# A change to a kernel

A Trainium2 kernel in Tile. Each change is traced through the code before it is run; then its result is given, and at the end why.

## The inputs

From the reference program:

~~~python
D_MODEL = 1024
BATCH = 1
SEQ = 512
DEPTH = 1
HEAD_DIM = 64
BLOCK = 128
EPS = 1e-6
NEG_INF = -1e30
SWA_Q_HEADS = 8
SWA_KV_HEADS = 2
SWA_WINDOW = 128
DIL_PATTERNS = ((128, 1), (512, 4), (2048, 16))
N_DIL = 3
DIL_HEADS = 4
SSM_GROUP = 16
SSM_GROUPS = 32
SSM_WIDTH = SSM_GROUP * SSM_GROUPS
SSM_STATE = 64
DT_MIN = 1e-3
DT_MAX = 1e-1
N_BRANCH = 3
FFN_DIM = 2816
CONV_WIDTH = 3
A_Q = SWA_Q_HEADS * HEAD_DIM
A_KV = SWA_KV_HEADS * HEAD_DIM
B_Q = N_DIL * DIL_HEADS * HEAD_DIM
B_KV = DIL_HEADS * HEAD_DIM
GATE_W = N_BRANCH * D_MODEL
IN_SPLITS = (A_Q, A_KV, A_KV, B_Q, B_KV, B_KV, SSM_WIDTH, GATE_W)
IN_WIDTH = A_Q + 2 * A_KV + B_Q + 2 * B_KV + SSM_WIDTH + GATE_W
kernel_name = "hybrid_swa_dilated_s5_gated_block"
~~~

The reference program's inputs, by name, type and shape:

~~~text
x: float32 [1, 512, 1024]
norm_mix: float32 [1, 1024]
w_in: float32 [1, 1024, 5632]
attn_sinks: float32 [1, 8]
ssm_lambda_re: float32 [1, 32, 64]
ssm_lambda_im: float32 [1, 32, 64]
ssm_log_dt: float32 [1, 32]
ssm_b_re: float32 [1, 32, 64, 16]
ssm_b_im: float32 [1, 32, 64, 16]
ssm_c_re: float32 [1, 32, 16, 64]
ssm_c_im: float32 [1, 32, 16, 64]
ssm_d: float32 [1, 512]
w_glu: float32 [1, 512, 512]
b_glu: float32 [1, 512]
w_branch_a: float32 [1, 512, 1024]
w_branch_b: float32 [1, 256, 1024]
w_branch_c: float32 [1, 512, 1024]
w_out: float32 [1, 1024, 1024]
norm_ffn: float32 [1, 1024]
w_up: float32 [1, 1024, 5632]
conv_w: float32 [1, 3, 5632]
conv_b: float32 [1, 5632]
w_down: float32 [1, 2816, 1024]
norm_final: float32 [1024]
~~~

## The kernel

This version passes the check below. Parts that the changes do not touch are left out, as marked.

~~~python
import math
from contextlib import ExitStack
import concourse.bass as bass
import concourse.tile as tile
from concourse import mybir
from concourse._compat import with_exitstack
from concourse.masks import make_identity
F32 = mybir.dt.float32
F32R = mybir.dt.float32r
I32 = mybir.dt.int32
AF = mybir.ActivationFunctionType
ALU = mybir.AluOpType
AX = mybir.AxisListType
T = 512
DM = 1024
KD = DM // 128
NT = T // 128
FF = 2816
NF = FF // 128
EPS = 1e-6
NEG = -1e30
SCALE = 0.125
C_QA, C_KA, C_VA, C_QD, C_KD, C_VD, C_U, C_G = 0, 512, 640, 768, 1536, 1792, 2048, 2560
@with_exitstack
def hybrid_block(
    ctx: ExitStack,
    tc: tile.TileContext,
    x, norm_mix, w_in, attn_sinks, lam_re, lam_im, log_dt, b_re, b_im, c_re, c_im, d_skip,
    w_glu, b_glu, w_branch_a, w_branch_b, w_branch_c, w_out, norm_ffn, w_up, conv_w, conv_b,
    w_down, norm_final, out,
):
    nc = tc.nc
    V, S, G, PE, SY = nc.vector, nc.scalar, nc.gpsimd, nc.tensor, nc.sync
    ctx.enter_context(tc.manual_schedule())
    const = ctx.enter_context(tc.tile_pool(name="const", bufs=1))
    st = ctx.enter_context(tc.tile_pool(name="st", bufs=4))
    hp_ = ctx.enter_context(tc.tile_pool(name="hT", bufs=1))
    yp = ctx.enter_context(tc.tile_pool(name="y8k", bufs=3))
    sl = ctx.enter_context(tc.tile_pool(name="sl", bufs=46))
    dr = ctx.enter_context(tc.tile_pool(name="dr", bufs=2, space=bass.MemoryType.DRAM))
    psp = ctx.enter_context(tc.tile_pool(name="psp", bufs=2, space=bass.MemoryType.PSUM))
    PSB = {"mm": 2, "sc": 2, "pt": 2, "o": 2}
    def slot(shape, dt=F32, name="s"):
        return sl.tile(shape, dt, tag="s", name=name)
    def y8(shape, dt=F32, name="y"):
        return yp.tile(shape, dt, tag="y8", name=name)
    def bank(tag, shape=(128, 512), name=None):
        return psp.tile(list(shape), F32, tag=tag, bufs=PSB[tag], name=name or tag)
    def cst(shape, name, dt=F32):
        return const.tile(shape, dt, name=name)
    def copy_act(o, i, scale=None):
        if scale is None:
            S.activation(o, i, AF.Copy)
        else:
            S.activation(o, i, AF.Copy, scale=scale)
    class Chunk:
        def __init__(self, loads, pieces):
            self.loads, self.defs, self.p = loads, pieces, {}
            self.own = pieces[0][2] is not None
        def load(self):
            self.raw = st.tile([128, 2048], F32, tag="raw", bufs=2, name="raw")
            for dst, src in self.loads:
                SY.dma_start(dst(self.raw), src)
        def split(self, i, hi_eng=None, lo_eng=None):
            shape, pairs, mk = self.defs[i]
            hi, lo = (mk or piece)(shape, "whi"), (mk or piece)(shape, "wlo")
            for view, src in pairs:
                r = src(self.raw)
                if hi_eng is None:
                    copy_act(view(hi), r)
                else:
                    hi_eng.tensor_copy(view(hi), r)
                (lo_eng or V).tensor_tensor(view(lo), r, view(hi).bitcast(F32), op=ALU.subtract)
            self.p[i] = (hi, lo)
    def piece(shape, tag):
        return st.tile(shape, F32R, tag=tag, name=tag)
    def full(t):
        return t
    def cols(w, c0):
        def v(r):
            return r[:, :].rearrange("p (k n) -> p k n", n=256)
        c = Chunk([(v, w.rearrange("(k p) n -> p k n", p=128)[:, :, c0:c0 + 256])],
                  [([128, 4, 256], [(lambda t: t[:, :, :], lambda r, i=i: v(r)[:, 4 * i:4 * i + 4, :])], None)
                   for i in range(2)])
        c.get = lambda k, a: tuple(t[:, k % 4, a * 128:a * 128 + 128] for t in c.p[k // 4])
        return c
    def qcols(w, cc):
        def v(r):
            return r[:, :].rearrange("p (k g n) -> p k g n", g=2, n=128)
        def src(r, i, j):
            return v(r)[:, 4 * i:4 * i + 4].rearrange("p k g (j d) -> p k j g d", j=2)[:, :, j, :, :]
        loads = []
        for g in range(2):
            c0 = C_QA + g * 256 + cc * 128
            loads.append((lambda r, g=g: v(r)[:, :, g, :],
                          w.rearrange("(k p) n -> p k n", p=128)[:, :, c0:c0 + 128]))
        c = Chunk(loads, [([128, 4, 2, 2, 64],
                           [(lambda t, j=j: t[:, :, j, :, :], lambda r, i=i, j=j: src(r, i, j)) for j in range(2)],
                           None) for i in range(2)])
        c.get = lambda k, a: tuple(t[:, k % 4, a, :, :].rearrange("p g d -> p (g d)") for t in c.p[k // 4])
        return c
    def rows(nk, n, loads):
        pc = 1024 // nk
        def v(r):
            return r[:, :].rearrange("p (k n) -> p k n", n=n)
        c = Chunk([(lambda r, d=d: d(v(r)), s) for d, s in loads],
                  [([128, nk, pc], [(lambda t: t[:, :, :], lambda r, i=i: v(r)[:, :, i * pc:(i + 1) * pc])], None)
                   for i in range(n // pc)])
        def get(k, a):
            o = a * 128 % pc
            return tuple(t[:, k, o:o + 128] for t in c.p[a * 128 // pc])
        c.get = get
        return c
    def krows(w, k0, nk, c0, mk=None):
        def v(r):
            return r[:, 0:nk * 512].rearrange("p (k n) -> p k n", n=512)
        c = Chunk([(v, w.rearrange("(k p) n -> p k n", p=128)[:, k0:k0 + nk, c0:c0 + 512])],
                  [([128, 2, 512], [(lambda t: t[:, :, :], lambda r, i=i: v(r)[:, 2 * i:2 * i + 2, :])], None)
                   for i in range(nk // 2)] if mk is None else
                  [([128, 1, 512], [(lambda t: t[:, :, :], lambda r, i=i: v(r)[:, i:i + 1, :])], mk)
                   for i in range(nk)])
        n = 2 if mk is None else 1
        c.get = lambda k: tuple(t[:, k % n, :] for t in c.p[k // n])
        return c
    def mm3(ps, w, xh, xl, first, last):
        wh, wl = w
        PE.matmul(ps, wh, xh, start=first, stop=False)
        PE.matmul(ps, wh, xl, start=False, stop=False)
        PE.matmul(ps, wl, xh, start=False, stop=last)
    def mm3m(ps, xh, xl, w, first, last):
        wh, wl = w
        PE.matmul(ps, xh, wh, start=first, stop=False)
        PE.matmul(ps, xh, wl, start=False, stop=False)
        PE.matmul(ps, xl, wh, start=False, stop=last)
    def tile_mm(ps, w, c, nk, act, o=slice(0, T)):
        for k in range(nk):
            xh, xl = act(k)
            mm3(ps[:, o], w.get(k, c), xh[:, o], xl[:, o], k == 0, k == nk - 1)
    units = []
    early = {}
    plan = {}
    def add(chunk, fn):
        units.append((chunk, fn))
        return len(units) - 1
    def before(u, *fns):
        plan.setdefault(u, []).extend(fns)
    def run(first, live):
        order, start, last = [], [], {}
        for u, (c, _) in enumerate(units):
            if id(c) not in last:
                order.append(c)
                start.append(u)
            last[id(c)] = u
        state = {"loaded": 1, "live": live}
        done = [0] * len(order)
        done[0] = len(first.defs)
        def load_to(n):
            while state["loaded"] < min(n, len(order)):
                order[state["loaded"]].load()
                state["loaded"] += 1
        def split_to(ci, n):
            if ci >= len(order):
                return
            c = order[ci]
            while done[ci] < min(n, len(c.defs)):
                if not c.own:
                    if state["live"] == 4:
                        return
                    state["live"] += 1
                c.split(done[ci], None, G if c.own and done[ci] % 2 else V)
                done[ci] += 1
            if done[ci] == len(c.defs):
                load_to(ci + 3)
        load_to(3)
        cur = -1
        for u, (c, fn) in enumerate(units):
            ci = order.index(c)
            cur = max(cur, ci)
            split_to(ci, 99)
            assert done[ci] == len(c.defs)
            if cur + 1 < len(order):
                left = len(order[cur + 1].defs) - done[cur + 1]
                split_to(cur + 1, done[cur + 1] - (-left // (start[cur + 1] - u)))
            for c2, n in early.get(u, []):
                split_to(order.index(c2), n)
            for f in plan.get(u, []):
                f()
            fn()
            if last[id(c)] == u and not c.own:
                state["live"] -= len(c.defs)
    queue = []
    deferring = [False]
    def emit(fn):
        if deferring[0]:
            queue.append(fn)
        else:
            fn()
    def pump(n):
        for _ in range(min(n, len(queue))):
            queue.pop(0)()
    def ts(o, i, s1, op0, s2=None, op1=None):
        if op1 is None:
            emit(lambda: V.tensor_scalar(o, i, s1, None, op0=op0))
        else:
            emit(lambda: V.tensor_scalar(o, i, s1, s2, op0=op0, op1=op1))
        return o
    def stt(o, a, s, b, op0, op1):
        emit(lambda: V.scalar_tensor_tensor(o, a, s, b, op0=op0, op1=op1))
        return o
    def tt(o, a, b, op, eng=None):
        emit(lambda: (eng or V).tensor_tensor(o, a, b, op=op))
        return o
    mhalf = cst([128, 1], "mhalf")
    V.memset(mhalf, -0.5)
    warm = cst([128, 1], "warm")
    S.activation(warm, mhalf, AF.Tanh)
    ident = cst([128, 128], "ident")
    make_identity(nc, ident)
    xa = [y8([128, 2, DM], name=f"x{i}") for i in range(2)]
    def load_x(t):
        SY.dma_start(xa[t // 2][:, t % 2, :], x[0, t * 128:(t + 1) * 128, :])
    load_x(0)
    load_x(1)
    vrow = cst([8, 128], "vrow")
    SY.dma_start(vrow, norm_mix.rearrange("o (k p) -> (o k) p", p=128))
    cu = [cols(w_in[0], C_U + c * 256) for c in range(2)]
    cu[0].load()
    prow = cst([48, 128], "prow")
    lrow = cst([48, 2], "lrow")
    SY.dma_start(prow[0:16, :], lam_re.rearrange("o (q g) p -> (o q) (g p)", g=2))
    SY.dma_start(prow[16:32, :], lam_im.rearrange("o (q g) p -> (o q) (g p)", g=2))
    SY.dma_start(lrow[32:48, :], log_dt.rearrange("o (q g) -> (o q) g", g=2))
    load_x(2)
    load_x(3)
    cu[1].load()
    vrow2 = cst([48, 128], "vrow2")
    drow = cst([48, 32], "drow")
    V.memset(vrow2, 0.0)
    SY.dma_start(vrow2[0:8, :], norm_ffn.rearrange("o (k p) -> (o k) p", p=128))
    SY.dma_start(vrow2[8:12, :], b_glu.rearrange("o (k p) -> (o k) p", p=128))
    SY.dma_start(drow[32:48, :], d_skip.rearrange("o (q c) -> (o q) c", c=32))
    braw = [slot([128, 16, 16], name="braw") for _ in range(2)]
    for tl, src in zip(braw, (b_re, b_im)):
        SY.dma_start(tl, src.rearrange("o (q g) p h -> (o g p) q h", g=2))
    craw = [slot([128, 4, 2, 64], name="craw") for _ in range(2)]
    for tl, src in zip(craw, (c_re, c_im)):
        for d in range(2):
            SY.dma_start(tl[:, :, d, :], src.rearrange("o (a b) h p -> (o b h) a p", b=8))
    sink = cst([128, 8], "sink")
    SY.dma_start(sink, attn_sinks.to_broadcast([128, 8]))
    hT = [hp_.tile([128, KD, T], F32R, tag=n, name=n) for n in ("hTh", "hTl")]
    stat = cst([128, 32], "stat")
    def rstd_of(dst, ss):
        V.tensor_scalar(dst, ss, 1.0 / DM, EPS, op0=ALU.mult, op1=ALU.add)
        G.tensor_tensor(dst, dst, mhalf.to_broadcast(list(dst.shape)), op=ALU.pow)
    def to_hT(pair, xs, gcol, dst, tags, hook=lambda: None):
        for kk in range(KD // 2):
            pb = bank(tags[kk % len(tags)], (128, 2, 256), name="nt")
            for a in range(2):
                for t in range(2):
                    k = 2 * kk + a
                    PE.transpose(pb[:, a, t * 128:(t + 1) * 128], xs[t](k), ident)
            o = slice(pair * 256, pair * 256 + 256)
            for k in (2 * kk, 2 * kk + 1):
                S.activation(dst[0][:, k, o], pb[:, k % 2, :], AF.Copy, scale=gcol[:, k:k + 1])
            for k in (2 * kk, 2 * kk + 1):
                V.scalar_tensor_tensor(dst[1][:, k, o], pb[:, k % 2, :], gcol[:, k:k + 1],
                                       dst[0][:, k, o].bitcast(F32), op0=ALU.mult, op1=ALU.subtract)
                hook()
    vcol = cst([128, 8], "vcol")
    vcol2 = cst([128, 48], "vcol2")
    bglu_h = cst([128, 4], "bglu_h")
    def square1(t):
        junk = st.tile([128, DM], F32, tag="whi", name="junk")
        S.activation(junk, xa[t // 2][:, t % 2, :], AF.Square, accum_out=stat[:, t:t + 1])
    def scale1(t):
        xv = xa[t // 2][:, t % 2, :]
        rstd_of(stat[:, 4 + t:5 + t], stat[:, t:t + 1])
        V.tensor_scalar(xv, xv, stat[:, 4 + t:5 + t], None, op0=ALU.mult)
    def trans1(pair, hook=lambda: None):
        to_hT(pair, [lambda k, i=i: xa[pair][:, i, k * 128:(k + 1) * 128] for i in range(2)], vcol[:, 0:8], hT,
              ("pt", "sc", "pt", "sc"), hook)
    def h_act(k):
        return hT[0][:, k, :], hT[1][:, k, :]
    P0_, P1_ = slice(0, 256), slice(256, 512)
    uT = [None]
    ups = {}
    def u_first(c):
        for a in range(2):
            ups[c, a] = bank("mm" if c == 0 else "o")
            for wl in range(2):
                for k in range(KD):
                    w, (xh, xl) = cu[c].get(k, a), h_act(k)
                    if wl:
                        PE.matmul(ups[c, a][:, P0_], w[1], xh[:, P0_], start=False, stop=k == KD - 1)
                    else:
                        PE.matmul(ups[c, a][:, P0_], w[0], xh[:, P0_], start=k == 0, stop=False)
                        PE.matmul(ups[c, a][:, P0_], w[0], xl[:, P0_], start=False, stop=False)
    def u_second(c):
        if c == 0:
            uT[0] = y8([128, 4, T], name="uT")
        for a in range(2):
            tile_mm(ups[c, a], cu[c], a, KD, h_act, P1_)
            copy_act(uT[0][:, 2 * c + a, :], ups[c, a])
    maskA = cst([128, 256], "maskA")
    maskB = cst([128, 256], "maskB")
# ... lines 307 to 310 left out
    def masks_pool():
        G.memset(maskA, 0.0)
        G.memset(maskB, 0.0)
        for m_, strict in ((maskA, 1), (maskB, 0)):
            G.affine_select(out=m_[:, 128:256], in_=m_[:, 128:256], pattern=[[-1, 128]], base=0,
                            channel_multiplier=1, compare_op=ALU.is_ge, fill=NEG)
            G.affine_select(out=m_[:, 0:128], in_=m_[:, 0:128], pattern=[[1, 128]], base=-strict,
                            channel_multiplier=-1, compare_op=ALU.is_ge, fill=NEG)
    def masks_dve():
        V.tensor_reduce(mod4, ident[:, :].rearrange("p (a b) -> p b a", b=4), axis=AX.X, op=ALU.add)
        V.tensor_scalar(mod4, mod4, -1.0, -NEG, op0=ALU.add, op1=ALU.mult)
        V.tensor_tensor(mask2[:, :].rearrange("p (a b) -> p a b", b=4),
                        maskB[:, 128:256].rearrange("p (a b) -> p a b", b=4),
                        mod4[:, None, :].to_broadcast([128, 32, 4]), op=ALU.min)
        V.tensor_scalar(nsink, sink, -1.0, None, op0=ALU.mult)
        V.tensor_reduce(i32, ident[:, :].rearrange("p (b c) -> p c b", c=32), axis=AX.X, op=ALU.add)
    cnt = [0]
    def tiny(n=16, dt=F32):
        cnt[0] += 1
        return cst([128, n], f"t{cnt[0]}", dt)[:, :]
    MUL, ADD, SUB = ALU.mult, ALU.add, ALU.subtract
    MAGIC = 12582912.0
    ex = [tiny() for _ in range(4)]
    exi = tiny(dt=I32)
    def exact_exp(o, i):
        c, k, r, p = ex
        ts(c, i, -87.0, ALU.max, 88.0, ALU.min)
        ts(k, c, 1.0 / math.log(2.0), MUL, MAGIC, ADD)
        ts(k, k, MAGIC, SUB)
        stt(r, k, -0.693359375, c, MUL, ADD)
        stt(r, k, 2.12194440e-4, r, MUL, ADD)
        ts(p, r, 1.0 / 5040.0, MUL)
        for f in (720.0, 120.0, 24.0, 6.0, 2.0, 1.0):
            stt(p, p, 1.0 / f, r, ADD, MUL)
        ts(exi, k, 127.0, ADD, 8388608.0, MUL)
        return stt(o, p, 1.0, exi.bitcast(F32), ADD, MUL)
    def exact_sincos(sn, cs, th):
        k, r, r2, s = ex
        ts(k, th, 2.0 / math.pi, MUL, MAGIC, ADD)
        ts(k, k, MAGIC, SUB)
        stt(r, k, -1.5703125, th, MUL, ADD)
        stt(r, k, -4.837512969970703125e-4, r, MUL, ADD)
# ... lines 353 to 364 left out
        ts(f, f, MAGIC, ADD)
        ts(f, f, MAGIC, SUB)
        q = stt(tiny(), f, -4.0, k, MUL, ADD)
        e1, e2, e3 = (ts(tiny(), q, float(v), ALU.is_equal) for v in (1, 2, 3))
# ... lines 369 to 380 left out
    def cmul(o, a, b, t, eng=None):
        tt(t[0], a[0], b[0], MUL, eng)
        tt(t[1], a[1], b[1], MUL, eng)
        tt(t[2], a[0], b[1], MUL, eng)
        tt(t[3], a[1], b[0], MUL, eng)
        tt(o[0], t[0], t[1], SUB, eng)
        tt(o[1], t[2], t[3], ADD, eng)
    pcol = cst([128, 48], "pcol")
# ... lines 389 to 391 left out
    def bc(v):
        return v[:, :, None].to_broadcast([128, 16, 16])
    def ssm_cols():
        V.tensor_copy(prow[32:48, :].rearrange("q (g p) -> q g p", g=2),
                      lrow[32:48, :, None].to_broadcast([16, 2, 64]))
        pp = bank("o")
        PE.transpose(pp[:, 0:48], prow, ident[0:48, 0:48])
        V.tensor_copy(pcol, pp[:, 0:48])
    def ssm_cols2():
        pp = bank("pt")
        PE.transpose(pp[:, 0:48], vrow2, ident[0:48, 0:48])
        V.tensor_copy(vcol2, pp[:, 0:48])
        V.tensor_scalar(bglu_h, vcol2[:, 8:12], 0.5, None, op0=ALU.mult)
    def ssm_scalars():
# ... lines 406 to 421 left out
        tmp2 = tt(tiny(), nr, li, MUL)
        tt(fi, fi, tmp2, SUB)
        tt(fi, fi, den, MUL)
        tt(mag4, mag, mag, MUL)
        tt(mag4, mag4, mag4, MUL)
        deferring[0] = False
    def ssm_phase():
        ct = [tiny() for _ in range(4)]
        def csq(a):
            o = (tiny(), tiny())
            cmul(o, a, a, ct, G)
            return o
        pw = [csq(csq((cs, sn)))]
        for _ in range(6):
            pw.append(csq(pw[-1]))
        te, ta = slot([128, 2, 16, 16], name="eb"), slot([128, 2, 16, 8], name="ea")
        tc_ = slot([128, 4, 16, 8], name="esc")
# ... lines 439 to 449 left out
    def ssm_b():
        deferring[0] = True
        W.append(y8([128, 2, 4, 16, 16], name="W"))
        wt.extend(slot([128, 2, 16, 16], name="wt") for _ in range(2))
        cmul([W[0][:, i, 3] for i in range(2)], [b[:, :, :] for b in braw], [bc(fr), bc(fi)],
             [t[:, i] for t in wt for i in range(2)])
        for tau in (2, 1, 0):
            cmul([W[0][:, i, tau] for i in range(2)], [W[0][:, i, tau + 1] for i in range(2)], [bc(ar), bc(ai)],
                 [t[:, i] for t in wt for i in range(2)])
        deferring[0] = False
    def ssm_c():
        v0 = slot([128, 2, 16, 16], name="V0")
        for i in range(2):
# ... lines 463 to 466 left out
            for g in range(2):
                copy_act(v0[64 * g:64 * g + 64, i], pbv[64 * g:64 * g + 64, :, g, :])
        V0.extend(v0[:, i] for i in range(2))
        DI.append(slot([128, 16, 32], name="DI"))
        tt(DI[0], i32[:, None, :].to_broadcast([128, 16, 32]), dcol[:, :, None].to_broadcast([128, 16, 32]), MUL)
        for i in range(2):
            for g in range(2):
                p = slice(64 * g, 64 * g + 64)
                copy_act(V0b[i][p, :, g, :], V0[i][p], scale=None if i == 0 else -1.0)
    def ssm_cpow():
        Vw.append(y8([128, 2, 4, 16, 16], name="Vw"))
        vt = [slot([128, 2, 16, 16], name="vt") for _ in range(2)]
        prev = V0
        for k in range(4):
            nxt = [Vw[0][:, i, k] for i in range(2)]
            cmul(nxt, prev, [bc(ar), bc(ai)], [t[:, i] for t in vt for i in range(2)], G)
            prev = nxt
            if k in (2, 3):
                yield
    INJ, OB, TZ, US, BDs = {}, {}, {}, {}, []
    def expand(dst, src, j, scale=None):
        for g in range(2):
            p = slice(64 * g, 64 * g + 64)
            copy_act(dst[p, :, :, g, :], src[p].rearrange("p k (t j) h -> p t k j h", j=4)[:, :, :, j, :], scale=scale)
    def ssm_bd(j):
        for i in range(2):
            expand(BDs[j % 2][i], W[0][:, i], j)
        US[j] = slot([128, 4, 128], name="us")
        for tau in range(4):
            V.tensor_copy(US[j][32 * tau:32 * tau + 32],
                          uT[0][32 * j:32 * j + 32].rearrange("p t (c a) -> p t c a", a=4)[:, :, :, tau])
    def ssm_inj(j):
        bd = BDs[j % 2]
        INJ[j] = [slot([128, 4, 128], name="inj") for _ in range(2)]
        for i in range(2):
            pb = bank("pt")
            for t in range(4):
                PE.transpose(pb[:, t * 128:(t + 1) * 128],
                             bd[i][:, t].rearrange("p k g h -> p (k g h)"), ident)
            copy_act(INJ[j][i][:, :, :], pb[:, :].rearrange("p (t c) -> p t c", t=4))
        pk = bank("o", (128, 4, 32))
        for t in range(4):
# ... lines 509 to 512 left out
        for ti in range(4):
            for to in range(ti + 1, 4):
                b = 3 - (to - ti)
                copy_act(tz[32 * ti:32 * ti + 32, :, to, :], pk[32 * b:32 * b + 32, :, :])
        for ti in range(4):
            tt(tz[32 * ti:32 * ti + 32, :, ti, :], pk[96:128, :, :],
               DI[0][96:128].rearrange("p (t j) c -> p t j c", j=4)[:, :, j, :], ADD)
    def ssm_ob(j):
        for i in range(2):
            expand(OB[j][i], Vw[0][:, i], j, None if i == 0 else -1.0)
    yS = []
    Es, Xs, A4s = {}, {}, {}
    def ssm_e(j):
        def v(tab):
            return tab.rearrange("p (t j) b -> p t j b", j=4)[:, :, j, :]
        b = [v(t)[:, :, None, :].to_broadcast([128, 4, 8, 16]) for t in eb]
        a = [v(t)[:, :, :, None].to_broadcast([128, 4, 8, 16]) for t in ea]
        E = [slot([128, 4, 8, 16], name="E") for _ in range(2)]
        t0 = slot([128, 4, 8, 16], name="et")
        tt(E[0], b[0], a[0], MUL, G)
        tt(t0, b[1], a[1], MUL, G)
        tt(E[0], E[0], t0, SUB, G)
        tt(E[1], b[0], a[1], MUL, G)
        tt(t0, b[1], a[0], MUL, G)
# ... lines 537 to 541 left out
    def ssm_m1(j):
# ... lines 543 to 545 left out
        for i in range(2):
            pb = bank("sc", (128, 4, 128))
            for t in range(4):
                PE.matmul(pb[:, t, :], inj[i][:, t, :], US[j][:, t, :], start=True, stop=True)
            s.append(pb[:, :, :].rearrange("p t c -> p (t c)"))
        a, b, zr, zi = (slot([128, 512], name="z")[:, :] for _ in range(4))
        tt(zr, s[0], Er, MUL)
# ... lines 553 to 555 left out
        tt(zr, zr, a, ADD, G)
        tt(zi, zi, b, SUB, G)
        a4 = A4s.pop(j)[:, :, :].rearrange("p t c -> p (t c)")
        V.tensor_tensor_scan(a, a4, zr, 0.0, op0=MUL, op1=ADD)
        V.tensor_tensor_scan(b, a4, zi, 0.0, op0=MUL, op1=ADD)
        X = [slot([128, 4, 128], name="X") for _ in range(2)]
        x3 = slot([128, 512], name="xt")[:, :]
        def sh(v):
            return v.rearrange("p (t c) -> p t c", c=128)[:, :, 0:127]
# ... lines 565 to 567 left out
        tt(x3, b, Ei, MUL)
        tt(X[0][:, :, 1:128], sh(zr), sh(x3), SUB, G)
        tt(zi, a, Ei, MUL)
        tt(b, b, Er, MUL)
        tt(X[1][:, :, 1:128], sh(zi), sh(b), ADD, G)
        Xs[j] = X
    def ssm_m2(j):
        if not yS:
            yS.append(y8([128, 4, T], name="yS"))
        X, tz, us, ob = Xs.pop(j), TZ.pop(j), US.pop(j), OB.pop(j)
        py = bank("o", (128, 4, 128))
# ... lines 579 to 583 left out
        for tau in range(4):
# ... lines 585 to 587 left out
            else:
                copy_act(o, py[32 * tau:32 * tau + 32])
    def to_nat(src, name, strided=False):
        pb = bank("pt")
        v = src[:, :].rearrange("p (i r) -> p r i", r=4) if strided else src[:, :].rearrange("p (b i) -> p b i", b=4)
        for b in range(4):
            PE.transpose(pb[:, b * 128:(b + 1) * 128], v[:, b, :], ident)
        o = slot([128, 4, 128], name=name)
        copy_act(o, pb[:, :].rearrange("p (b c) -> p b c", b=4))
        return o
    proj = {}
    def proj_unit(chunk, a, key):
        def fn():
            ps = bank("mm")
            tile_mm(ps, chunk, a, KD, h_act)
            proj[key] = slot([128, T], name="pj")
            copy_act(proj[key], ps)
        return add(chunk, fn)
    ya = []
    VA = []
    def attn_a(i):
# ... lines 609 to 612 left out
        P = {}
# ... lines 614 to 639 left out
        yield
        if not ya:
            ya.extend(y8([128, 4, T], F32R, name=f"ya{n}") for n in range(2))
        po = bank("o")
        for kb in range(nk):
            pTs = []
            for g in range(2):
# ... lines 647 to 649 left out
                pT = slot([128, T], name="pTA")
                copy_act(pT, pb)
                pTs.append(pT)
            yield
            for g in range(2):
# ... lines 655 to 657 left out
        o = slice(i * 128, i * 128 + 128)
        copy_act(ya[0][:, :, o], pov)
        tt(ya[1][:, :, o], pov, ya[0][:, :, o].bitcast(F32), SUB)
        yield
    zh, zl, yc = {}, {}, []
    GC = math.sqrt(2.0 / math.pi)
    def gelu(t):
        y = yS[0][:, t, :]
        a = slot([128, T], name="ge")
        S.activation(a, y, AF.Square, scale=math.sqrt(0.044715))
        stt(a, a, 1.0, y, ADD, MUL)
        yield
        S.activation(a, a, AF.Tanh, scale=GC)
        stt(y, a, 1.0, y, ADD, MUL)
        yield
        zh[t], zl[t] = slot([128, T], F32R, name="zh"), slot([128, T], F32R, name="zl")
        copy_act(zh[t], y)
        tt(zl[t], y, zh[t][:, :].bitcast(F32), SUB)
        yield
    def glu_unit(chunk, t):
        def fn():
            if not yc:
                yc.extend(y8([128, 4, T], F32R, name=f"yc{i}") for i in range(2))
            ps = bank("mm")
            tile_mm(ps, chunk, t, 4, lambda k: (zh[k], zl[k]))
            a = slot([128, T], name="gl")
            S.activation(a, ps, AF.Tanh, bias=bglu_h[:, t:t + 1], scale=0.25)
            stt(a, a, 1.0, yS[0][:, t, :], ADD, MUL)
            copy_act(yc[0][:, t, :], a, scale=0.25)
            stt(yc[1][:, t, :], a, 0.25, yc[0][:, t, :].bitcast(F32), MUL, SUB)
        return add(chunk, fn)
    yb = {}
    VB = {}
    def r4(v):
        return v.rearrange("p (i r) -> p r i", r=4)
    def attn_b(hp):
# ... lines 694 to 725 left out
        d1 = dr.tile([T, 4], F32, tag="d1", name="d1")
        nlp = cst([128, 4, 2, 2], f"nlpB{hp}")
        SQ = G
# ... lines 729 to 762 left out
        ew = cst([128, 3, 8], f"ewB{hp}")
        tt(ew, mn[:, None, :].to_broadcast([128, 3, 8]), nf, SUB)
        S.activation(ew, ew, AF.Exp)
        tt(lf, lf, ew, MUL)
# ... lines 767 to 770 left out
        d2 = dr.tile([T, 2], F32, tag="d2", name="d2")
# ... lines 772 to 786 left out
        for e in range(2):
# ... lines 788 to 790 left out
            pT = slot([128, T], name="pTB")
            copy_act(pT, pb)
            pTs.append(pT)
        for i in range(4):
            for e in range(2):
# ... lines 796 to 803 left out
        for kb in range(2):
            pTs = []
            first = 1 if kb == 0 else 0
            for e in range(2):
# ... lines 808 to 811 left out
                pT = slot([128, T], name="pTB")
                copy_act(pT[:, first * 128:], pb[:, first * 128:])
                pTs.append(pT)
            yield
            for i in range(first, 4):
# ... lines 817 to 819 left out
                              VB[hp][0][:, vb, 64 * e:64 * e + 64], pTs[e][:, i * 128:(i + 1) * 128],
                              start=False, stop=(kb == 1 and i == 3), skip_group_check=True)
        yb[hp] = [slot([128, T], F32R, name="yb") for _ in range(2)]
        copy_act(yb[hp][0], po)
        tt(yb[hp][1], po, yb[hp][0][:, :].bitcast(F32), SUB)
        yield
    m, th = {}, {}
    def gate_unit(chunk, a, b, d):
        def fn():
            ps = bank("mm")
            tile_mm(ps, chunk, a, KD, h_act)
            t = slot([128, T], name="th")
            S.activation(t, ps, AF.Tanh, scale=0.5)
            if b == 0:
                m[d] = t
            else:
                th[b, d] = t
        return add(chunk, fn)
    def gate_chunks(b):
        return [cols(w_in[0], C_G + b * DM + c * 256) for c in range(4)]
    mh, ml = {}, {}
    def branch_unit(chunk, a, nk, act, b, d):
        def fn():
            ps = bank("mm" if b == 0 or d % 4 < 2 else "o", name="mm")
            tile_mm(ps, chunk, a, nk, act)
            if b == 0:
                stt(m[d], m[d], 1.0, ps, ADD, MUL)
                return
            t = th.pop((b, d))
            stt(t, t, 1.0, ps, ADD, MUL)
            tt(m[d], m[d], t, ADD, G if b == 1 or d < 7 else V)
            if b == 2:
                if d:
                    mix(d - 1)
                if d == 7:
                    mix(d)
        return add(chunk, fn)
    def mix(d):
        mh[d], ml[d] = slot([128, T], F32R, name="mh"), slot([128, T], F32R, name="ml")
        copy_act(mh[d], m[d], scale=0.5)
        stt(ml[d], m[d], 0.5, mh[d][:, :].bitcast(F32), MUL, SUB)
    def branch_units(nk, loads, act, b):
        n = 2048 // nk
        us_ = []
        for c in range(DM // n):
            ch = rows(nk, n, loads(c * n, n))
            for a in range(n // 128):
                us_.append(branch_unit(ch, a, nk, act, b, c * (n // 128) + a))
        return us_
    x1 = []
    acc = {}
    ssq, fss = cst([128, 16], "ssq"), cst([128, 16], "fss")
    xs = {}
    h2 = []
    def h2_act(k):
        return h2[0][:, k, :], h2[1][:, k, :]
    def residual(t, half, ps, sq):
        o = slice(half * 512, half * 512 + 512)
        v = x1[t // 2][:, t % 2, o]
        tt(v, v, ps, ADD)
        S.activation(ps, v, AF.Square, accum_out=sq[:, half * 4 + t:half * 4 + t + 1])
    def rms(t, sq):
        r = sq[:, 8 + t:9 + t]
        tt(r, sq[:, t:t + 1], sq[:, 4 + t:5 + t], ADD)
        rstd_of(r, r)
        return r
    def out_unit(chunk, pair, half, ci, last):
        def fn():
            if not x1:
                x1.extend(y8([128, 2, DM], name=f"x1{i}") for i in range(2))
                for t in range(NT):
                    SY.dma_start(x1[t // 2][:, t % 2, :], x[0, t * 128:(t + 1) * 128, :])
            toks = (2 * pair, 2 * pair + 1)
            first = ci == (0 if half == 0 else 0)
            order = [(t, k) for k in range(4) for t in toks]
            if first:
                for t in toks:
                    acc[t] = bank(("sc", "o") [half] if pair == 0 else ("sc", "mm")[half], name="acc")
            if ci == 1:
                order = [(t, k) for t in toks for k in range(4)]
            for t, k in order:
                kk = ci * 4 + k
                o = slice(t * 128, t * 128 + 128)
                mm3m(acc[t], mh[kk][:, o], ml[kk][:, o], chunk.get(k), kk == 0, kk == KD - 1)
                if kk == KD - 1:
                    residual(t, half, acc[t], ssq)
                    if last:
                        r = rms(t, ssq)
                        xs[t] = [slot([128, 512], name="xs") for _ in range(2)]
                        for hf in range(2):
                            ts(xs[t][hf], x1[t // 2][:, t % 2, hf * 512:hf * 512 + 512], r, MUL)
        return fn
    def norm2(pair, tags):
        if not h2:
            h2.extend(hp_.tile([128, KD, T], F32R, tag=n, name=n + "2") for n in ("hTh", "hTl"))
        to_hT(pair, [lambda k, x_=xs[2 * pair + i]: x_[k // 4][:, k % 4 * 128:k % 4 * 128 + 128] for i in range(2)],
              vcol2[:, 0:8], h2, tags)
    cpar = cst([128, 4, NF * 2], "cpar")
    cws = []
    def conv_load():
        for i in range(2):
            cws.append(slot([88, 128], name="cw"))
            for a in range(2):
                k = 2 * i + a
                src = conv_w[0, k] if k < 3 else conv_b[0]
                SY.dma_start(cws[i][44 * a:44 * a + 44, :], src.rearrange("(k p) -> k p", p=128))
    def conv_params():
        for i in range(2):
            pb = bank("pt")
            PE.transpose(pb[:, 0:88], cws[i], ident[0:88, 0:88])
            V.tensor_copy(cpar[:, 2 * i:2 * i + 2, :].rearrange("p a k -> p (a k)"), pb[:, 0:88])
    def conv(dst, ps, f):
        S.activation(dst, ps, AF.Identity, bias=cpar[:, 3, f:f + 1], scale=cpar[:, 2, f:f + 1])
        stt(dst[:, 1:T], ps[:, 0:T - 1], cpar[:, 1, f:f + 1], dst[:, 1:T], MUL, ADD)
        stt(dst[:, 2:T], ps[:, 0:T - 2], cpar[:, 0, f:f + 1], dst[:, 2:T], MUL, ADD)
    gh, gl, cc = {}, {}, {}
    fps = {}
    def up_use(c, a, val):
        ps = fps.pop((c, a, val))
        if c not in cc:
            cc[c] = y8([128, 4, T], name="cc")
        t = cc[c]
        f = 2 * c + a
        if not val:
            conv(t[:, a, :], ps, f)
            S.activation(t[:, a, :], t[:, a, :], AF.Silu)
            return
        v = t[:, 2 + a, :]
        conv(v, ps, NF + f)
        tt(v, v, t[:, a, :], MUL)
        gh[f], gl[f] = slot([128, T], F32R, name="gh"), slot([128, T], F32R, name="gl")
        copy_act(gh[f], v)
        tt(gl[f], v, gh[f][:, :].bitcast(F32), SUB)
    def up_unit(chunk, c, a, val, o, tag):
        def fn():
            if o.start == 0:
                fps[c, a, val] = bank(tag, name="up")
            tile_mm(fps[c, a, val], chunk, a, KD, h2_act, o)
            if o.stop == T:
                up_use(c, a, val)
        return fn
    gfin = []
    def load_gfin():
        gfin.append(hp_.tile([128, DM], F32, tag="hTh", name="gfin"))
        SY.dma_start(gfin[0], norm_final[None, :].to_broadcast([128, DM]))
    DTAG = (("mm", "mm", "o", "o"), ("sc", "sc", "pt", "pt"))
    def down_unit(chunk, half, k0, n):
        def fn():
            if k0 == 0:
                for t in range(NT):
                    acc[t] = bank(DTAG[half][t], name="acc")
            order = [(t, k) for k in range(n) for t in range(NT)]
            if k0 + n == NF:
                order = [(t, k) for t in range(NT) for k in range(n)]
            for t, k in order:
                o = slice(t * 128, t * 128 + 128)
                kk = k0 + k
                mm3m(acc[t], gh[kk][:, o], gl[kk][:, o], chunk.get(k), kk == 0, kk == NF - 1)
                if kk == NF - 1:
                    residual(t, half, acc[t], fss)
                    if half == 1:
                        r = rms(t, fss)
                        row = x1[t // 2][:, t % 2, :]
                        for hf in range(2):
                            o = slice(hf * 512, hf * 512 + 512)
                            stt(row[:, o], row[:, o], r, gfin[0][:, o], MUL, MUL)
                            SY.dma_start(out[0, t * 128:(t + 1) * 128, o], row[:, o])
        return fn
    wup = bank("o", name="wup")
    for i in range(44):
        PE.transpose(wup[:, 0:128], ident, ident)
    square1(0)
    scale1(0)
    square1(1)
    scale1(1)
    masks_pool()
    for i in range(2):
        V0b.append(slot([128, 16, 2, 16], name="V0b"))
        G.memset(V0b[i], 0.0)
    for j in range(2):
        BDs.append([slot([128, 4, 4, 2, 16], name="bd") for _ in range(2)])
        for i in range(2):
            G.memset(BDs[j][i], 0.0)
    pv = bank("o")
    PE.transpose(pv[:, 0:8], vrow, ident[0:8, 0:8])
    V.tensor_copy(vcol, pv[:, 0:8])
    ssm_scalars()
    cu[0].split(0, None, G)
    trans1(0)
    cu[0].split(1, V, V)
    square1(2)
    square1(3)
    u_first(0)
    scale1(2)
    scale1(3)
    cu[1].split(0, V, G)
    cu[1].split(1, V, G)
    ssm_cols()
    V.tensor_copy(vrow2[32:48, :].rearrange("q (b c) -> q b c", b=4), drow[32:48, None, :].to_broadcast([16, 4, 32]))
    trans1(1, lambda: pump(2))
    for j in range(4):
        OB[j] = [slot([128, 4, 4, 2, 16], name="ob") for _ in range(2)]
        TZ[j] = slot([128, 4, 4, 32], name="tz")
        for t in (*OB[j], TZ[j]):
            G.memset(t, 0.0)
    masks_dve()
    u_first(1)
    ssm_cols2()
    ssm_c()
    pump(36)
    u_second(0)
    add(cu[1], lambda: u_second(1))
    for c in range(2):
        ch = qcols(w_in[0], c)
        for a in range(2):
            proj_unit(ch, a, ("qA", 2 * c + a))
    ch = cols(w_in[0], C_KA)
    proj_unit(ch, 0, "kA")
    proj_unit(ch, 1, "vA")
    for c, ch in enumerate(gate_chunks(0)):
        for a in range(2):
            gate_unit(ch, a, 0, 2 * c + a)
    for c0, key in ((C_KD, lambda a: ("kB", a)), (C_QD, lambda a: ("qB", 0, a)), (C_VD, lambda a: ("vB", a)),
                    (C_QD + 256, lambda a: ("qB", 1, a)), (C_QD + 512, lambda a: ("qB", 2, a))):
        ch = cols(w_in[0], c0)
        for a in range(2):
            proj_unit(ch, a, key(a))
    def loads_a(c0, n):
        v = w_branch_a[0].rearrange("(g j d) n -> g d j n", g=2, j=4)
        return [(lambda r, g=g: r[64 * g:64 * g + 64, :, :], v[g][:, :, c0:c0 + n]) for g in range(2)]
    branch_units(4, loads_a, lambda k: (ya[0][:, k, :], ya[1][:, k, :]), 0)
    for c, ch in enumerate(gate_chunks(1)):
        for a in range(2):
            gate_unit(ch, a, 1, 2 * c + a)
    gc = gate_chunks(2)
    for c, ch in enumerate(gc[:2]):
        for a in range(2):
            gate_unit(ch, a, 2, 2 * c + a)
    ch = rows(4, 512, [(lambda r: r, w_glu[0].rearrange("(k p) n -> p k n", p=128))])
    for t in range(4):
        glu_unit(ch, t)
    wb = w_branch_b[0].rearrange("(k p) n -> p k n", p=128)
    branch_units(2, lambda c0, n: [(lambda r: r, wb[:, :, c0:c0 + n])], lambda k: (yb[k][0], yb[k][1]), 1)
    for c, ch in enumerate(gc[2:]):
        for a in range(2):
            gate_unit(ch, a, 2, 4 + 2 * c + a)
    wc = w_branch_c[0].rearrange("(k p) n -> p k n", p=128)
    branch_units(4, lambda c0, n: [(lambda r: r, wc[:, :, c0:c0 + n])],
                 lambda k: (yc[0][:, k, :], yc[1][:, k, :]), 2)
    u_out = len(units)
    mk = lambda shape, tag: slot(shape, F32R, name="wo")
    ko = [krows(w_out[0], 4 * (i % 2), 4, 512 * (i // 2), mk if i < 2 else None) for i in range(4)]
    for pair, half, last in ((0, 0, False), (0, 1, True), (1, 1, False), (1, 0, True)):
        for ci in range(2):
            add(ko[2 * half + ci], out_unit(ko[2 * half + ci], pair, half, ci, last))
    for u, i, n in ((63, 0, 1), (64, 0, 2), (65, 0, 3), (66, 0, 4), (66, 1, 1), (67, 1, 2), (68, 1, 3), (69, 1, 4),
                    (69, 2, 1), (70, 2, 2), (71, 3, 1), (72, 3, 2)):
        early.setdefault(u, []).append((ko[i], n))
    u_up = len(units)
    for c in range(NF // 2):
        cg, cv = cols(w_up[0], c * 256), cols(w_up[0], FF + c * 256)
        for o in ((P0_, P1_) if c == 0 else (slice(0, T),)):
            for val, ch in enumerate((cg, cv)):
                for a in range(2):
                    add(ch, up_unit(ch, c, a, val, o, ("mm", "o")[val]))
    u_down = len(units)
    for half in range(2):
        k0 = 0
        for n in (2, 4, 4, 4, 4, 4):
            ch = krows(w_down[0], k0, n, half * 512)
            add(ch, down_unit(ch, half, k0, n))
            k0 += n
    def st_(g):
        return lambda: next(g)
    CP = ssm_cpow()
    A = [attn_a(i) for i in range(4)]
    B = [attn_b(i) for i in range(2)]
    before(0, lambda: pump(99), ssm_b, lambda: pump(6), ssm_phase)
    before(1, lambda: pump(9))
    before(2, lambda: pump(9))
    before(3, lambda: ssm_bd(0))
    before(4, lambda: ssm_inj(0), lambda: ssm_bd(1), lambda: ssm_e(0), st_(CP))
    before(5, lambda: ssm_inj(1), lambda: ssm_bd(2))
    before(6, lambda: ssm_inj(2), lambda: ssm_bd(3), lambda: ssm_m1(0), st_(CP), lambda: ssm_e(1))
    before(7, lambda: ssm_inj(3), st_(A[0]))
    before(8, lambda: VA.append(to_nat(proj["vA"], "VA")), lambda: ssm_ob(0), st_(A[0]))
    before(9, lambda: ssm_m2(0), lambda: ssm_ob(1), lambda: ssm_m1(1), lambda: ssm_e(2))
    before(10, lambda: ssm_ob(2), st_(A[0]), st_(A[1]))
    before(11, lambda: ssm_ob(3), st_(A[0]), st_(A[1]))
    before(12, lambda: ssm_m2(1), lambda: ssm_m1(2), lambda: ssm_e(3))
    before(13, st_(A[1]), st_(A[2]))
    before(14, st_(A[1]), st_(A[2]))
    before(15, st_(A[1]), lambda: ssm_m2(2), lambda: ssm_m1(3))
    before(16, st_(A[2]), st_(A[3]))
    before(17, st_(A[2]), st_(A[3]))
    before(18, st_(A[2]), lambda: ssm_m2(3))
    before(19, st_(A[3]))
    before(20, st_(A[3]), lambda: VB.setdefault(0, [to_nat(proj["vB", 0], "VB0")]))
    before(21, st_(A[3]), lambda: VB[0].append(to_nat(proj["vB", 0], "VB1", True)))
    before(22, lambda: VB.setdefault(1, [to_nat(proj["vB", 1], "VB0")]))
    before(23, lambda: VB[1].append(to_nat(proj["vB", 1], "VB1", True)))
    for u, h in ((25, 0), (26, 0), (28, 0), (30, 0), (31, 1), (32, 1), (33, 0), (34, 1), (35, 0), (36, 0), (36, 1),
                 (37, 0), (38, 0), (39, 1), (41, 1), (42, 1), (43, 1), (44, 1)):
        before(u, st_(B[h]))
    for t in range(4):
        g = gelu(t)
        for i in range(3):
            before(37 + t + i, st_(g))
    before(27, conv_load)
    before(30, conv_params)
    before(u_out + 5, lambda: norm2(0, ("pt", "o", "pt", "o")))
    before(u_up + 2, lambda: norm2(1, ("pt", "sc", "pt", "sc")))
    before(u_down + 1, load_gfin)
    run(cu[1], 2)
_INS = ['x', 'norm_mix', 'w_in', 'attn_sinks', 'ssm_lambda_re', 'ssm_lambda_im', 'ssm_log_dt', 'ssm_b_re',
        'ssm_b_im', 'ssm_c_re', 'ssm_c_im', 'ssm_d', 'w_glu', 'b_glu', 'w_branch_a', 'w_branch_b', 'w_branch_c',
        'w_out', 'norm_ffn', 'w_up', 'conv_w', 'conv_b', 'w_down', 'norm_final']
_OUTS = [((1, 512, 1024), 'float32')]
def kernel(**inputs):
    import numpy as _np
    import concourse.bacc as _bacc
    import concourse.tile as _tile
    from concourse import mybir as _mybir
    from concourse.bass_utils import run_bass_kernel_spmd as _run
    nc = _bacc.Bacc("TRN2", target_bir_lowering=False, num_devices=1)
    arrays, args = {}, []
    for name in _INS:
        a = _np.ascontiguousarray(inputs[name])
        arrays[f"in_{name}_dram"] = a
        args.append(nc.dram_tensor(f"in_{name}_dram", a.shape, _mybir.dt.from_np(a.dtype), kind="ExternalInput").ap())
    for i, (shape, dtype) in enumerate(_OUTS):
        dt = _mybir.dt.from_np(_np.dtype(dtype))
        args.append(nc.dram_tensor(f"out_{i}_dram", shape, dt, kind="ExternalOutput").ap())
    with _tile.TileContext(nc) as tc:
        hybrid_block(tc, *args)
    r = _run(nc, [arrays], core_ids=[0])
    return r.results[0]["out_0_dram"]
~~~

## The check

Each version is built for the chip and then run in the instruction-level simulator with its race detector on. The run must end, and the outputs must be finite and agree with the reference within bounds. A version can fail by a data race, a semaphore race, a deadlock, NaN or inf, wrong values, a read of memory that it has not written, or a refusal by the build. The simulator fills memory that was never written with NaN and refuses most reads of bytes that still belong to an earlier tile. Tile gives a tile its slot at its first write; tiles of one tag take their slots in the order in which the code first writes them, while other ready work may be reordered; a deadlock over slots is found when the kernel is built.

## Change 1, to the kernel above

~~~diff
--- before.py
+++ after.py
@@ -138,6 +138,7 @@
             mm3(ps[:, o], w.get(k, c), xh[:, o], xl[:, o], k == 0, k == nk - 1)
     units = []
     early = {}
+    later = []
     plan = {}
     def add(chunk, fn):
         units.append((chunk, fn))
@@ -183,7 +184,9 @@
                 split_to(cur + 1, done[cur + 1] - (-left // (start[cur + 1] - u)))
             for c2, n in early.get(u, []):
                 split_to(order.index(c2), n)
-            for f in plan.get(u, []):
+            fs = list(later)
+            later.clear()
+            for f in plan.get(u, []) + fs:
                 f()
             fn()
             if last[id(c)] == u and not c.own:
@@ -932,24 +935,25 @@
         S.activation(dst, ps, AF.Identity, bias=cpar[:, 3, f:f + 1], scale=cpar[:, 2, f:f + 1])
         stt(dst[:, 1:T], ps[:, 0:T - 1], cpar[:, 1, f:f + 1], dst[:, 1:T], MUL, ADD)
         stt(dst[:, 2:T], ps[:, 0:T - 2], cpar[:, 0, f:f + 1], dst[:, 2:T], MUL, ADD)
-    gh, gl, cc = {}, {}, {}
+    gh, gl, cc = {}, {}, []
     fps = {}
     def up_use(c, a, val):
         ps = fps.pop((c, a, val))
-        if c not in cc:
-            cc[c] = y8([128, 4, T], name="cc")
-        t = cc[c]
+        if not cc:
+            cc.append(y8([128, 4, T], name="cc"))
         f = 2 * c + a
+        g, v = cc[0][:, a, :], cc[0][:, 2 + a, :]
         if not val:
-            conv(t[:, a, :], ps, f)
-            S.activation(t[:, a, :], t[:, a, :], AF.Silu)
+            conv(g, ps, f)
+            later.append(lambda: S.activation(g, g, AF.Silu))
             return
-        v = t[:, 2 + a, :]
         conv(v, ps, NF + f)
-        tt(v, v, t[:, a, :], MUL)
-        gh[f], gl[f] = slot([128, T], F32R, name="gh"), slot([128, T], F32R, name="gl")
-        copy_act(gh[f], v)
-        tt(gl[f], v, gh[f][:, :].bitcast(F32), SUB)
+        def product():
+            tt(v, v, g, MUL)
+            gh[f], gl[f] = slot([128, T], F32R, name="gh"), slot([128, T], F32R, name="gl")
+            copy_act(gh[f], v)
+            later.append(lambda: tt(gl[f], v, gh[f][:, :].bitcast(F32), SUB))
+        later.append(product)
     def up_unit(chunk, c, a, val, o, tag):
         def fn():
             if o.start == 0:
@@ -1127,6 +1131,7 @@
             before(37 + t + i, st_(g))
     before(27, conv_load)
     before(30, conv_params)
+    before(u_out + 2, lambda: S.activation(warm, mhalf, AF.Silu))
     before(u_out + 5, lambda: norm2(0, ("pt", "o", "pt", "o")))
     before(u_up + 2, lambda: norm2(1, ("pt", "sc", "pt", "sc")))
     before(u_down + 1, load_gfin)
~~~

### Trace

1. The hunks, in order.
 - Hunk 1 adds a Python list `later = []` beside `plan`. It touches no memory on the chip.
 - Hunk 2, in `run`, copies `later` into `fs`, clears it, and calls `plan.get(u, []) + fs` before `fn()`.
 - Hunk 3 changes `cc` from a dict with one y8 tile per `c` to a list holding one y8 tile. `Silu` on `g` moves to the next unit, `product` moves to the next unit, and the `gl` subtract moves one unit further. It touches tag y8 (3 slots), tag s (46 slots), and the dicts `gh` and `gl`.
 - Hunk 4 adds at `u_out + 2` a ScalarE `Silu` from `mhalf` [128,1] to `warm` [128,1].

2. Does the drain lose or repeat an entry? `fs = list(later)` and `later.clear()` run before the loop, so an entry that `product` appends while the loop runs lands in the emptied list and belongs to the next unit. `plan.get(u, []) + fs` builds a new list, so `plan` is not mutated. Neither `run` nor `up_use` rebinds `later`, so the closure resolves to the one list.

3. Unit numbers. Before `u_out` there are 1 + 4 + 2 + 8 + 10 + 8 + 8 + 4 + 4 + 8 + 4 + 8 = 69 units, so `u_out` = 69. Eight out units give `u_up` = 77. For c = 0 there are eight units (77 to 84), and `up_use` fires only where `o.stop == T`, at 81 to 84. Each later c has four units, so c = 10 ends at 124 and `u_down` = 125. The hunks add no unit, so the fixed keys 63 to 72 in `early` keep their meaning.

4. First trip, c = 0, second half.
 - Unit 81: `conv` writes g0; `later` = [silu g0].
 - Unit 82: silu g0; `conv` g1; `later` = [silu g1].
 - Unit 83: silu g1; `conv` v0; `later` = [product 0].
 - Unit 84: product 0 multiplies v0 by g0, copies `gh[0]`, appends gl 0; `conv` v1; `later` = [gl 0, product 1].
 Each g has passed its Silu before its product. `f`, `g` and `v` are locals of one `up_use` call, so a lambda cannot see a later call's values.

5. Does the single `cc` lose data when c = 1 starts? Unit 85 runs gl 0, then product 1 (reads g1, v1, writes v1 and `gh[1]`), and only then `conv` writes g0. The last reader of g0 was product 0 in unit 84. Unit 86 runs gl 1, silu g0 and then `conv` writes g1, whose last reader was product 1 in unit 85. Unit 87 rewrites v0, last read by gl 0 in unit 85. Unit 88 rewrites v1, last read by gl 1 in unit 86. Every overwrite is later in the code than its last read.

6. Those pairs cross engines: V reads g0 in product 0, S writes g0 in the next `conv`. Are they ordered at run time? All accesses are slices of one Tile tile, and a read followed by a write of overlapping bytes is a tracked dependence that gets its semaphore. The 00-overview page of the Trainium skill says engines run in parallel and synchronize only through semaphores, so issue order would not suffice here; the tracked dependence supplies the wait. The same holds for the V-to-S chain `conv` stt, then Silu in place, and the S-to-V chain Silu, then product.

7. y8 slots. `x1` holds two of three and `cc` the third. Formerly each `cc[c]` needed its predecessor's release. Had the tile stayed per c, the first write for c = 1 would precede gl 1's read of the old tile in the code, and under `tc.manual_schedule()` V's stts of `conv`, which wait for that write, would stand ahead of gl 1: a slot cycle. With one `cc.append(y8(...))` there is no second allocation, and no other y8 tile is created afterwards. The first write still comes in unit 81, after the users of the earlier y8 tiles other than `x1`. No cycle forms.

8. Tag s. First writes run gh 0 (unit 84), gl 0 then gh 1 (85), gl 1 (86): the order gh, gl, gh, gl is kept though gl is written late. At the end 22 × 2 = 44 of 46 slots are in use. Is anything else alive? `xs` is last read by `norm2(1)` at unit 79, before gh 0; `mh`, `ml` and the `wo` pieces are last read by unit 76, and the `cw` tiles by `conv_params` at 30. The deferral only delays demand for slots.

9. PSUM. `ps` is read only inside `conv`, which stays in `fn`; `product` and the delayed Silu touch SBUF only. The "mm" and "o" banks are therefore released by the same instructions as before. In unit 85 V sees product 1 before `conv` g0's stts; product 1 needs silu g1, issued on S in unit 83. Nothing waits on a later instruction.

10. Middle trip, c = 5, units 101 to 104: unit 101 starts with gl 8 and product 9, 102 with gl 9 and silu g0, 103 with silu g1, 104 with product 10. The pattern repeats exactly.

11. Last trip. Unit 124 (c = 10, a = 1, val) leaves `later` = [gl 20, product 21]. Unit 125 runs both, then `down_unit` with k0 = 0, n = 2 reads only `gh[0..1]` and `gl[0..1]`. Unit 126 runs `load_gfin` and gl 21. Does any matmul need `gh[21]` or `gl[21]` sooner? With n = 2, 4, 4, 4, 4, 4 the last chunk has k0 = 18, so kk = 21 first occurs in unit 130. Both were written by then, under those dict keys, and `later` is empty after 126.

12. `load_gfin` in unit 126 takes the `hTh` slot. Its previous reader is `h2_act` in the up matmuls, ending in unit 124. None of the delayed operations reads `h2`, so the reuse is unaffected.

13. The added warm activation at unit 71. `mhalf` is written by the memset and stays live for `rstd_of`; `warm` is a bufs=1 const written by Tanh earlier on the same engine and read by nobody. Both are fp32 SBUF, legal for ScalarE. Does an active Silu set harm its neighbours? The neighbours are Copy and Square. The ScalarE page says the back end puts a load before each activation that needs one, so correctness does not rest on the warm call.

14. The omitted parts, attn_a, attn_b, gelu and the ssm functions, run before unit 69 with `later` empty and do not use `cc`; nothing in the diff depends on their unseen lines.

15. Weighing. No fault came out of the steps. The riskiest new access is `conv` overwriting g0 of the shared `cc` while a product of the previous c may be outstanding; `tt(v, v, g, MUL)`, run by `for f in plan.get(u, []) + fs` ahead of `fn()`, puts the read first and Tile's dependence orders it. The forecast is that the version ends with the same values and passes.

Verdict before the run: it passes the check (chance of passing: 94 in 100).

### Result

The version passed the check.

## Why change 1 passed

A near version deadlocked:

~~~text
DeadlockException: Deadlock detected!
Tile raw_4557 (needed by I-4558, InstDMACopy from kernel.py::63) is waiting for a slot of tag 'raw' (without tag= or offset=, a tile's tag is its name) of pool 'st' (bufs=2); all of that tag's slots are held by raw_4277, raw_4482.
Tile cc_4549 (needed by I-4550, InstActivation from kernel.py::935) is waiting for a slot of tag 'y8' of pool 'y8k' (bufs=3); all of that tag's slots are held by cc_4414, x10_3929, x11_3930.
If the tiles on a line above must be live at the same time, raise bufs= for their tag or give some of them another tag.
  line 1159, in kernel: with _tile.TileContext(nc) as tc:
~~~

From that version to this one:

~~~diff
--- before.py
+++ after.py
@@ -936,20 +936,19 @@
         stt(dst[:, 1:T], ps[:, 0:T - 1], cpar[:, 1, f:f + 1], dst[:, 1:T], MUL, ADD)
         stt(dst[:, 2:T], ps[:, 0:T - 2], cpar[:, 0, f:f + 1], dst[:, 2:T], MUL, ADD)
-    gh, gl, cc = {}, {}, {}
+    gh, gl, cc = {}, {}, []
     fps = {}
     def up_use(c, a, val):
         ps = fps.pop((c, a, val))
-        if c not in cc:
-            cc[c] = y8([128, 4, T], name="cc")
-        t = cc[c]
+        if not cc:
+            cc.append(y8([128, 4, T], name="cc"))
         f = 2 * c + a
+        g, v = cc[0][:, a, :], cc[0][:, 2 + a, :]
         if not val:
-            conv(t[:, a, :], ps, f)
-            later.append(lambda: S.activation(t[:, a, :], t[:, a, :], AF.Silu))
+            conv(g, ps, f)
+            later.append(lambda: S.activation(g, g, AF.Silu))
             return
-        v = t[:, 2 + a, :]
         conv(v, ps, NF + f)
         def product():
-            tt(v, v, t[:, a, :], MUL)
+            tt(v, v, g, MUL)
             gh[f], gl[f] = slot([128, T], F32R, name="gh"), slot([128, T], F32R, name="gl")
             copy_act(gh[f], v)
~~~

The likeliest place to break is the y8 tag with three slots. Two are held by `x1`, which the down units still need, so one is left for `cc`.

The change defers the `gl` subtract by two units. Gl 1 therefore comes in unit 86, while unit 85 already runs `conv` for c = 1. A new tile per `c` would have its first write in unit 85 and need the slot of a tile that gl 1 still reads later in the code.

The near version does exactly that with `cc[c] = y8(...)`. Its message names `cc_4549`, needed by an activation (the one in `conv`), waiting while `cc_4414`, `x10_3929` and `x11_3930` hold the slots. That `cc_4414` is the c = 0 tile is likely; the message does not say it. The `raw` line is likely a consequence.

Here `if not cc: cc.append(...)` allocates once, so no release is needed. The reuse becomes overwriting of slices, and each old read precedes its overwrite in the code: product 0 (unit 84) before g0 (85), product 1 (85) before g1 (86), gl 0 (85) before v0 (87), gl 1 (86) before v1 (88). Tile's dependence tracking supplies the waits.

What decides is Tile's rule that a slot is released only after all its tile's accessors, together with the engine order that `tc.manual_schedule()` fixes, which keeps gl 1 behind the stts of `conv`; the message shows only which tiles hold the slots.

The trace in hindsight. The forecast was right. Step 7 decided it: it named the three y8 slots and the cycle that a per-`c` tile would make, which is the near version's message. Steps 4, 5, 10 and 11 closed the slice reuse.

No trace step's argument fails, but step 14 wrongly lists `gelu` among the omitted parts: it is printed in full. The recount gives `u_out` 69, `u_up` 77, `u_down` 125, and gl 21 in unit 126 against its first use in unit 130.

The pass settles for the simulator the cross-engine order in step 6 and that tag s does not run out of slots (step 8). Step 14 touched left-out lines, but `later` and `cc` stay empty until unit 81, so nothing hangs on them. A chip was not run.

To carry over. When work on a tile is deferred past the code that first writes the next tile of its tag, count the tag's slots and check whether the held tile's last reader is still to come. If one tile is reused instead, check that each slice's last read precedes its overwrite in the code.
